# A change to a kernel

A Trainium2 kernel in raw Bass. Each change is traced through the code before it is run; then its result is given, and at the end why.

## The inputs

From the reference program:

~~~python
D_MODEL = 1024
BATCH = 1
SEQ = 2048
DEPTH = 1
DEC_BATCH = 8
DEC_SEQ = 8
PAST_LEN = 2048
PAGE_SIZE = 128
CONV_DIM = 1024
CONV_WIDTH = 3
N_HEADS = 8
N_KV_HEADS = 2
HEAD_DIM = 128
ATT_DIM = N_HEADS * HEAD_DIM
N_IDX_HEADS = 8
IDX_DIM = 64
TOPK_MAX = 256
Q_BLOCK = 128
EPS = 1e-6
NEG_INF = -1e30
kernel_name = "gated_conv_dsa_parallel_hybrid_step"
_drawn_inputs = setup_inputs
def setup_inputs(seed: int = 0) -> dict:
    key = jax.random.key(seed)
    ks = jax.random.split(key, 24)
    f32 = jnp.float32
    n_pages = PAST_LEN // PAGE_SIZE
    n_used = DEC_BATCH * n_pages
    n_phys = n_used + max(1, n_used // 4)
    p_cols = int(sum(_proj_sizes()))
    page_table = jax.random.permutation(ks[0], n_phys)[:n_used].reshape(DEC_BATCH, n_pages).astype(jnp.int32)
    nrm = lambda k, shape, s: jax.random.normal(k, shape, f32) * s
    return {
        "x_prompt": nrm(ks[1], (BATCH, SEQ, D_MODEL), 1.0),
        "x_sample": nrm(ks[2], (DEC_BATCH, DEC_SEQ, D_MODEL), 1.0),
        "c_prompt": nrm(ks[3], (BATCH, D_MODEL), 1.0),
        "c_sample": nrm(ks[4], (DEC_BATCH, D_MODEL), 1.0),
        "cache_k": nrm(ks[5], (DEPTH, n_phys, PAGE_SIZE, N_KV_HEADS, HEAD_DIM), 1.0),
        "cache_v": nrm(ks[6], (DEPTH, n_phys, PAGE_SIZE, N_KV_HEADS, HEAD_DIM), 1.0),
        "cache_kidx": nrm(ks[7], (DEPTH, n_phys, PAGE_SIZE, IDX_DIM), 1.0),
        "state_conv": nrm(ks[8], (DEPTH, DEC_BATCH, CONV_WIDTH - 1, CONV_DIM), 1.0),
        "page_table": page_table,
        "norm_g": 1.0 + nrm(ks[9], (DEPTH, D_MODEL), 0.05),
        "w_mod": nrm(ks[10], (DEPTH, D_MODEL, 3 * D_MODEL), 0.5 * D_MODEL ** -0.5),
        "b_mod": nrm(ks[11], (DEPTH, 3 * D_MODEL), 0.02),
        "w_in": nrm(ks[12], (DEPTH, D_MODEL, p_cols), D_MODEL ** -0.5),
        "conv_w": nrm(ks[13], (DEPTH, CONV_WIDTH, CONV_DIM), CONV_WIDTH ** -0.5),
        "q_norm": 1.0 + nrm(ks[14], (DEPTH, HEAD_DIM), 0.05),
        "k_norm": 1.0 + nrm(ks[15], (DEPTH, HEAD_DIM), 0.05),
        "w_proj_a": nrm(ks[16], (DEPTH, CONV_DIM, D_MODEL), CONV_DIM ** -0.5),
        "w_proj_b": nrm(ks[17], (DEPTH, ATT_DIM, D_MODEL), ATT_DIM ** -0.5),
        "w_out": nrm(ks[18], (DEPTH, D_MODEL, D_MODEL), D_MODEL ** -0.5),
    }
def setup_inputs(seed=0):
    import zlib
    import numpy as np
    out = dict(_drawn_inputs(seed))
    spreads = {}
    factors = {'cache_k': 6.474, 'cache_v': 5.188, 'cache_kidx': 5.534, 'q_norm': 8.0}
    for name, (base, spread) in spreads.items():
        noise = np.random.default_rng([zlib.crc32(name.encode()), seed]).standard_normal(out[name].shape)
        drawn = base * np.exp(spread * noise) if base else spread * noise
        out[name] = __import__('jax').numpy.asarray(drawn.astype(out[name].dtype))
    for name, factor in factors.items():
        out[name] = (out[name] * factor).astype(out[name].dtype)
    return out
~~~

## The kernel

This version passes the check below. Parts that the changes do not touch are left out, as marked.

~~~python
from contextlib import ExitStack
import numpy as np
import concourse.bass as bass
from concourse import mybir
F32, F32R = mybir.dt.float32, mybir.dt.float32r
BF16, F16 = mybir.dt.bfloat16, mybir.dt.float16
U32, I32 = mybir.dt.uint32, mybir.dt.int32
ALU = mybir.AluOpType
ACT = mybir.ActivationFunctionType
AX_X = mybir.AxisListType.X
P = 128
D = 1024
SEQ = 2048
NSEQ, NNEW = 8, 8
PAGE = 128
NPAGES = 16
PAST = NPAGES * PAGE
RUN = PAST // P
PER_PAGE = PAGE // RUN
HEADS, KV, HD = 8, 2, 128
IH, ID = 8, 64
TOPK = 256
EPS = 1e-6
NEG = -1e30
TILE = 512
TILES = SEQ // TILE
BLOCKS = TILE // P
KC = D // P
NS = NSEQ * NNEW
STEPS = 28
ACT_COPIES = 3
LATE_COPIES = SEQ // (2 * P)
SIZES = [("uh", 1024), ("ub", 1024), ("uc", 1024), ("za", 1024), ("q", 1024), ("k", 256), ("v", 256),
         ("qi", 512), ("ki", 64), ("wi", 8), ("zb", 1024), ("ga", 1024), ("gb", 1024)]
OFFSET = {}
_at = 0
for _name, _size in SIZES:
    OFFSET[_name] = _at
    _at += _size
PROJ_A = [("ki", 0)] + [("k", h) for h in range(KV)] + [("v", h) for h in range(KV)] \
    + [("q", h) for h in range(HEADS)] + [("qi", i) for i in range(IH // 2)]
PROJ_B = [(n, f) for f in range(KC) for n in ("uh", "uc", "ub", "za")] \
    + [(n, f) for f in range(KC) for n in ("ga", "pa")] \
    + [("gb", f) for f in range(KC)] + [("zb", f) for f in range(KC)]
# ... lines 45 to 50 stand in the diff
PBANK = {jp: i % 4 for i, jp in enumerate(PRODUCTS)}
class Signal:
    def __init__(self, sem, values, known, by=1):
        self.sem, self.values, self.known, self.by, self.n = sem, values, known, by, 0
    def mark(self, *event):
        self.n += self.by
        self.values[event] = self.n
        return self.sem, self.by
    def at(self, *event):
        return self.sem, self.values[event] if self.known else 1
    def end(self):
        return self.sem, max(self.values.values(), default=1)
def program(nc, ins, outs, plan):
    known = bool(plan)
    ctx = ExitStack()
    def signal(name, by=1):
        return Signal(ctx.enter_context(nc.semaphore(name)), plan.setdefault(name, {}), known, by)
    banks = plan.setdefault("banks", {})
    def bank(*key):
        return banks[key] if known else 4
    base = (nc.sbuf_base + 63) // 64 * 64
    cursor = [base]
    def region(size):
        at = cursor[0]
        cursor[0] += (size + 63) // 64 * 64
        assert cursor[0] <= nc.sbuf_usable_end, (cursor[0], nc.sbuf_usable_end)
        return at
    def at(name, shape, dt, offset):
        return nc.alloc_sbuf_tensor_at(name, shape, dt, offset=offset)
    def own(name, shape, dt=F32):
        size = int(np.prod(shape[1:])) * (2 if dt in (BF16, F16) else 4)
        return at(name, shape, dt, region(size))
    rKT, rV, rKH, rKL = region(16384), region(16384), region(8192), region(8192)
    rH, rW, rB, rM, rS = region(32768), region(24576), region(32768), region(16384), region(32768)
# ... lines 85 to 93 left out
    WR = [at(f"WR{i}", [P, KC, P], F32, rW + 8192 * i) for i in range(3)]
    WLH = [at(f"WLH{i}", [P, 2, KC, P], F32R, rW + 8192 * i) for i in range(3)]
    WL, WH = ([a[:, part] for a in WLH] for part in range(2))
# ... lines 97 to 187 left out
    sKR = [at(f"sKR{i}", [P, RUN, ID], F32, rS + 8192 + 4352 + 8448 + 4096 * i) for i in range(2)]
    sKX = [at(f"sKX{i}", [P, RUN, P], F32, rM + 8192 * i) for i in range(2)]
    sKPH = [at(f"sKPH{i}", [P, TILE], F32R, rS + 8192 + 4352 + 4096 * i) for i in range(2)]
    sKPL = [at(f"sKPL{i}", [P, TILE], F32R, rS + 8192 + 4352 + 2048 + 4096 * i) for i in range(2)]
    sPG = [at(f"sPG{i}", [P, RUN, KV * HD], F32, a) for i, a in enumerate((rH, rH + 16384, rW))]
    sKPT = at("sKPT", [P, PAST], F32, rW + 16384)
    sL = at("sL", [P, PAST + NS], F32, rM)
    sPT = at("sPT", [P, RUN, P], F32, rT)
    sPTN = at("sPTN", [NS, P], F32, rT + 8192)
    sXR = at("sXR", [NS, D], F32, rM + 4096)
    ROWS = at("ROWS", [58, P], F32, rT)
    C9 = at("C9", [9, D], F32, rM + 4096)
    ST16 = at("ST16", [2 * NSEQ, D], F32, rM + 8192)
    SCT = at("SCT", [P, KC, 9], F32, rM + 12288)
    TABLE = own("TABLE", [P, NSEQ], I32)
    PIECE = own("PIECE", [P, 1], I32)
    TABLEF = own("TABLEF", [P, NSEQ])
    PIECEF = own("PIECEF", [P, 1])
    ROW = own("ROW", [P, NSEQ], U32)
    ps = [ctx.enter_context(nc.psum_tensor(f"ps{i}", [P, TILE], F32)) for i in range(8)]
    rows_in = signal("rows_in", 16)
    mw_in = [signal(f"mw_in{i}", 16) for i in range(8)]
    x_in, xs_in = signal("x_in", 16), signal("xs_in", 16)
    biased, conv_t, conv_store, constants_v, xs_mod = (
        signal(n) for n in ("biased", "conv_t", "conv_store", "constants_v", "xs_mod"))
    abs_values = plan.setdefault("abs_values", {})
    PAIRS = range(NSEQ // 2)
    PAGE_USES = [(what, 2 * u + e) for u in PAIRS for what in "kv" for e in range(2)]
    page_slot = lambda *use: PAGE_USES.index(use) % 3
    KEY_GROUPS = [(e, kv, c) for e in range(2) for kv in range(KV) for c in range(4)]
    first_row = lambda e, kv: 64 * e + 32 * kv
    by_slot = lambda row: row.rearrange("t (q i) -> t i q", i=RUN)
    SAMPLE_ITEMS = NSEQ * 4 // 2
# ... lines 221 to 226 stand in the diff
    table_in, table_row, piece, kx_dup = signal("table_in", 16), signal("table_row"), signal("piece"), signal("kx_dup")
    kx_in = [signal(f"kx_in{i}", 16) for i in range(2)]
    pg_in = [signal(f"pg_in{i}", 16) for i in range(3)]
    q_out = [signal(f"q_out{i}", 16) for i in range(2)]
    ma_out = [signal(f"ma_out{i}", 16) for i in range(2)]
    y_out = [signal(f"y_out{i}", 16) for i in range(2)]
    k_out, ki_out, v_out, s_out = (signal(n, 16) for n in ("k_out", "ki_out", "v_out", "s_out"))
    constants = signal("constants")
    dve_step, pool_step, act_step = signal("dve_step"), signal("pool_step"), signal("act_step")
    silu_c, prep_t, prep_c = signal("silu_c"), signal("prep_t"), signal("prep_c")
    mod_mm, mod_row, mod_t, mod_ready = signal("mod_mm"), signal("mod_row"), signal("mod_t"), signal("mod_ready")
    sumsq, var, root_x, xnorm = (signal(n) for n in ("sumsq", "var", "root_x", "xnorm"))
    x_t, x_mod, h_high, h_ready = (signal(n) for n in ("x_t", "x_mod", "h_high", "h_ready"))
    w_high, w_split = signal("w_high"), signal("w_split")
    product, evac = signal("product"), signal("evac")
    s_parts, s_parts_copy = signal("s_parts"), signal("s_parts_copy")
    aux_done, root, kt_ready, w8_ready, a_done = (
        signal(n) for n in ("aux_done", "root", "kt_ready", "w8_ready", "a_done"))
    idx_done, relu, scored, causal, mask = (signal(n) for n in ("idx_done", "relu", "scored", "causal", "mask"))
    kx_t, kx_high, kx_split, s_idx, s_sum, s_score_t = (
        signal(n) for n in ("kx_t", "kx_high", "kx_split", "s_idx", "s_sum", "s_score_t"))
    u_ready, taps, conv, ba_high, ba_ready, gate_mul = (
        signal(n) for n in ("u_ready", "taps", "conv", "ba_high", "ba_ready", "gate_mul"))
    qk, logits, row_max, expd, diag, p_t, p_copy, p_copy_a, pv, rb, rb_copy, attn, attn_z = (
        signal(n) for n in ("qk", "logits", "row_max", "expd", "diag", "p_t", "p_copy", "p_copy_a", "pv", "rb",
                            "rb_copy", "attn", "attn_z"))
    k_high, k_split, k_whole = (signal(n) for n in ("k_high", "k_split", "k_whole"))
    q_high, q_split = signal("q_high"), signal("q_split")
    gb_out, gb_in = signal("gb_out", 16), [signal(f"gb_in{i}", 16) for i in range(2)]
    bb_high, bb_low_pool, bb_low_dve = signal("bb_high"), signal("bb_low_pool"), signal("bb_low_dve")
    bb_ready_at = lambda t, k, p: (bb_low_dve if p == "P" and k % 2 else bb_low_pool).at(t, k if p == "P" else 0, p)
    merged, mg_ready = signal("merged"), signal("mg_ready")
    gated, y_t, y_sum = signal("gated"), signal("y_t"), signal("y_sum")
    s_bx, s_bx_copy, s_kt, s_kt_copy, s_qk, s_logits, s_exp, s_pt, s_pt_copy, s_scaled, s_pv, s_turned, s_attn, s_attn_z = (
        signal(n) for n in ("s_bx", "s_bx_copy", "s_kt", "s_kt_copy", "s_qk", "s_logits", "s_exp", "s_pt",
                            "s_pt_copy", "s_scaled", "s_pv", "s_turned", "s_attn", "s_attn_z"))
# ... lines 263 to 268 stand in the diff
        return [(c, min(TILE, w - c)) for c in range(0, w, TILE)]
    def weights(t, n, f):
        if n in ("pa", "pb", "wo"):
            src, col = ins[{"pa": "w_proj_a", "pb": "w_proj_b", "wo": "w_out"}[n]], f * P
        else:
            src, col = ins["w_in"], OFFSET[n] + f * P
        return src[0].rearrange("(k p) n -> p k n", p=P)[:, :, col:col + P]
    key_quarter = lambda t, f: (f // 4, slice(f % 4 * (t + 1) * P, (f % 4 + 1) * (t + 1) * P))
    key_quarters = lambda n, f: {1: [0, 1], 2: [2, 3], 3: [4], 4: [5], 5: [6], 6: [7]}.get(f, []) if n == "zb" else []
    UNITS = [(b, pr) for b in range(BLOCKS) for pr in range(HEADS // 2)]
    PT_USES = [(t, u, c) for t in range(TILES) for u, (b, pr) in enumerate(UNITS) for c in range((BLOCKS * t + b + 2) // 2)]
    PT_NUMBER = {use: n for n, use in enumerate(PT_USES)}
    p_use = lambda *use: PT_NUMBER[use]
    p_slot = lambda *use: PT_NUMBER[use] % 3
    on_act = lambda t, u, c: c < (LATE_COPIES if late_runs(t, u) else ACT_COPIES)
    p_copied = lambda t, u, c: (p_copy_a if on_act(t, u, c) else p_copy).at(t, u, c)
    def p_free(engine, t, u, c):
        before = p_use(t, u, c) - 3
        if before >= 0 and PT_USES[before][0] == t:
            engine.wait_ge(*pv.at(*PT_USES[before]))
    scores = lambda t: SC0 if t == 0 else SC
    late_blocks = lambda t: (2, 3) if t == TILES - 1 else ()
    late_runs = lambda t, u: [(b, r) for b in late_blocks(t) for r in range(4) if u == 4 * (b - 2) + r]
    index_blocks = lambda t: [b for b in range(BLOCKS) if width(BLOCKS * t + b) > TOPK]
    NORMED = [i for i, (n, f) in enumerate(PROJ_A) if n in ("k", "q")]
    s3 = lambda ap: ap.rearrange("p (s t) -> p s t", s=NSEQ)
    last_part = lambda t: parts(t)[-1]
    block = ctx.enter_context(nc.Block())
    @block.sync
    def _(sp):
        def load_w(j):
            if j >= len(GEMMS):
# ... lines 301 to 307 stand in the diff
            sp.dma_start(MW[f % 8][:, :, :], ins["w_mod"][0].rearrange("(k p) n -> p k n", p=P)[:, :, f * P:f * P + P]
                         ).then_inc(*mw_in[f % 8].mark(f))
        def load_x(t):
            if t:
                sp.wait_ge(*attn_z.at(t - 1, UNITS[-1]))
            sp.dma_start(XN[:, :, :], ins["x_prompt"][0, t * TILE:(t + 1) * TILE].rearrange("(b p) d -> p b d", p=P)
                         ).then_inc(*x_in.mark(t, "P"))
            if t == 0:
                sp.dma_start(sXN[:, :], ins["x_sample"].rearrange("s t d -> (s t) d")).then_inc(*x_in.mark(t, "S"))
        def row(name):
            a = ins[name]
            return a.rearrange("a (k p) -> (a k) p", p=P)
        for a, n, src in ((0, 8, row("norm_g")), (8, 24, row("b_mod")),
                          (32, 24, ins["conv_w"][0].rearrange("w (k p) -> (w k) p", p=P)),
                          (56, 1, ins["q_norm"]), (57, 1, ins["k_norm"])):
            sp.dma_start(ROWS[a:a + n, :], src).then_inc(*rows_in.mark(a))
        sp.dma_start(C9[0:1, :], ins["c_prompt"]).then_inc(*rows_in.mark("c0"))
        sp.dma_start(C9[1:9, :], ins["c_sample"]).then_inc(*rows_in.mark("c1"))
        sp.dma_start(ST16[:, :], ins["state_conv"][0].rearrange("s w d -> (s w) d")).then_inc(*rows_in.mark("all"))
        for f in range(8):
            load_mw(f)
        load_x(0)
        for s in range(NSEQ):
            sp.dma_start(TABLE[:, s:s + 1], ins["page_table"][s].unsqueeze(1).to_broadcast([NPAGES, PER_PAGE]).unsqueeze(2),
                         allow_slow_non_contiguous=True).then_inc(*table_in.mark(s))
        for f in range(8, 16):
            load_mw(f)
        for j in range(3):
            load_w(j)
        for f in range(16, 24):
            load_mw(f)
        def store_a(t, i):
            n, f = PROJ_A[i]
            r = slice(t * TILE, (t + 1) * TILE)
# ... lines 342 to 349 left out
            if n == "v":
                sp.wait_ge(*a_done.at(t, i, "P"))
                sp.dma_start(outs["v_prompt"][0, 0, r, f].rearrange("(b p) d -> p b d", p=P),
                             V[:, BLOCKS * t:BLOCKS * (t + 1), f * HD:(f + 1) * HD]).then_inc(*v_out.mark(t, f))
            if n == "q":
                sp.wait_ge(*a_done.at(t, i, "P"))
                sp.dma_start(q_scratch[t, :, f], QO[f % 2][:, :]).then_inc(*q_out[f % 2].mark(t, f))
            if t == 0 and n in ("k", "v") and f == 1:
                sp.wait_ge(*a_done.at(t, i, "S"))
                name, src = ("k_sample", sKO) if n == "k" else ("v_sample", sV)
                sp.dma_start(outs[name][0].rearrange("s t h d -> (s t) (h d)"), src[:, :]).then_inc(*s_out.mark(n))
            if t == 0 and n == "ki":
                sp.wait_ge(*a_done.at(t, i, "S"))
                sp.dma_start(outs["kidx_sample"][0].rearrange("s t d -> (s t) d"), sKIO[:, :]).then_inc(*s_out.mark(n))
        def load_q(t, u):
            b, pr = UNITS[u]
            if u >= 2:
                sp.wait_ge(*qk.at(t, u - 2))
            elif u == 0:
                sp.wait_ge(*gate_mul.at(t, KC - 1, "P"))
                sp.wait_ge(*ma_out[0].at(t, KC - 2))
                sp.wait_ge(*ma_out[1].at(t, KC - 1))
                sp.wait_ge(*q_out[0].at(t, 6))
                sp.wait_ge(*q_out[1].at(t, 7))
                if t == 0:
                    sp.wait_ge(*s_pv.at(PAIRS[-1], 1))
            sp.dma_start(QU[u % 2][:, :, :], q_scratch[t, :, 2 * pr:2 * pr + 2, b * P:(b + 1) * P]
                         ).then_inc(*q_in[u % 2].mark(t, u))
        def load_gate(t, f):
            sp.dma_start(GB[:, f, :], gb_scratch[t, f]).then_inc(*gb_in[f % 2].mark(t, f))
        def store_y(t, f):
            sp.wait_ge(*y_sum.at(t, f, "P"))
            sp.dma_start(outs["y_prompt"][0, t * TILE:(t + 1) * TILE, f * P:(f + 1) * P].rearrange("(b p) d -> p b d", p=P),
# ... lines 383 to 390 stand in the diff
                store_a(t, i)
            for i in range(len(PROJ_B)):
# ... lines 393 to 398 stand in the diff
                n, f = GEMMS[j - 2][1:]
                if n == "pa":
                    sp.wait_ge(*gate_mul.at(t, f, "P"))
                    sp.dma_start(ma_scratch[t, f], T[3 + f % 2][:, :]).then_inc(*ma_out[f % 2].mark(t, f))
                n, f = GEMMS[j - 1][1:]
                if n == "gb":
                    sp.wait_ge(*evac.at(j - 1, "P"))
                    sp.dma_start(gb_scratch[t, f], GB[:, f, :]).then_inc(*gb_out.mark(t, f))
            for u in range(len(UNITS)):
                if u >= 2 or t == 0:
                    load_q(t, u)
                if (t, u) == (0, 1):
# ... lines 411 to 416 stand in the diff
            if t + 1 < TILES:
                load_x(t + 1)
            j = first + len(PROJ_A) + len(PROJ_B)
            for f in range(KC):
                if f >= 2:
                    sp.wait_ge(*merged.at(t, f - 2, "P"))
                else:
                    sp.wait_ge(*pv.at(t, len(UNITS) - 1))
                    sp.wait_ge(*ma_out[f].at(t, KC - 2 + f))
                sp.dma_start(T[1 + f % 2][:, :], ma_scratch[t, f]).then_inc(*ma_in[f % 2].mark(t, f))
# ... lines 427 to 432 stand in the diff
                else:
                    sp.wait_ge(*merged.at(t, KC - 1, "P"))
                sp.dma_start(XR[f % 2][:, :, :], ins["x_prompt"][0, t * TILE:(t + 1) * TILE, f * P:(f + 1) * P]
                             .rearrange("(b p) d -> p b d", p=P)).then_inc(*xr_in[f % 2].mark(t, f))
                if t == 0 and f == 0:
# ... lines 438 to 443 stand in the diff
                store_y(t, f)
            if t == 0:
                sp.wait_ge(*y_sum.at(t, KC - 1, "S"))
                sp.dma_start(outs["y_sample"].rearrange("s t d -> (s t) d"), sYO[:, :]).then_inc(*s_out.mark("y"))
                sp.wait_ge(*conv_store.at("S"))
                sp.dma_start(outs["conv_sample"][0].rearrange("s w d -> (s w) d"), sCO[:, :]).then_inc(*s_out.mark("conv"))
        sp.wait_ge(*conv_store.at("P"))
        sp.dma_start(outs["conv_prompt"][0, 0], CO[:, :]).then_inc(*s_out.mark("last"))
        for sig in (*q_out, *ma_out, *y_out, k_out, ki_out, v_out, s_out):
            sp.wait_ge(*sig.end())
    @block.scalar
    def _(act):
        def link(ins_):
# ... lines 457 to 463 stand in the diff
        act.activation(C9[:, :], C9[:, :], ACT.Silu).then_inc(*silu_c.mark())
        def norm(t):
            act.wait_ge(*x_in.at(t, last_part(t)))
            for b in range(BLOCKS - 1):
                link(act.activation(JUNK[:, 0:D], XN[:, b, :], ACT.Square, accum_out=SS[:, b:b + 1]))
            b = BLOCKS - 1
            act.activation(JUNK[:, 0:D], XN[:, b, :], ACT.Square, accum_out=SS[:, b:b + 1]).then_inc(*sumsq.mark(t, "P"))
            if t == 0:
                act.wait_ge(*sumsq.at(t, "P"))
                act.activation(JUNK[0:NS, 0:D], sXN[:, :], ACT.Square, accum_out=NEED[0:NS, 0:1]).then_inc(*sumsq.mark(t, "S"))
            for p in parts(t):
                v, r, n = (SV, RT, P) if p == "P" else (NEED[:, 1:2], NEED[:, 2:3], NS)
                act.wait_ge(*var.at(t, p))
                act.activation(r[0:n], v[0:n], ACT.Sqrt).then_inc(*root_x.mark(t, p))
        def modulate(t):
            if t == 0:
                act.wait_ge(*mod_ready.at("AM"))
            for k in range(KC):
                act.wait_ge(*x_t.at(t, k))
                if k >= 2:
                    act.wait_ge(*h_ready.at(t, k - 2, "P"))
                elif t:
                    act.wait_ge(*mg_ready.at(t - 1, KC - 2 + k, "P"))
                act.activation(T[3 + k % 2][:, :], ps[bank("x_t", t, k)][:, :], ACT.Identity,
                               bias=MOD[:, k, 0:1], scale=AM[:, k, 0:1]).then_inc(*x_mod.mark(t, k))
        def parts_out(t, j):
            if t == 0:
                act.wait_ge(*s_parts.at(j))
                act.activation(sRAW[:, :, :].rearrange("p l c -> p (l c)"), ps[bank("parts", j)][:, 0:2 * P], ACT.Copy
                               ).then_inc(*s_parts_copy.mark(j))
        def evac_a(t, i, j):
            parts_out(t, j)
            n, f = PROJ_A[i]
            for p in parts(t):
# ... lines 498 to 502 left out
                elif t and i == 0:
# ... lines 504 to 566 left out
        def evac_b(t, i, j):
            parts_out(t, j)
            n, f = PROJ_B[i]
            for p in parts(t):
# ... lines 571 to 575 left out
                if n == "uh":
                    if f:
                        act.wait_ge(*conv.at(t, f - 1, p))
                    elif p == "P":
                        act.wait_ge(*scored.at(relus[0] - 1))
                    dst = tt[1][:, :]
                elif n == "uc":
                    dst = tt[2][:, :]
                elif n == "ub":
                    dst = tt[3][:, :]
                elif n == "za":
                    dst, func = tt[4][:, :], ACT.Silu
                elif n == "ga":
# ... lines 589 to 593 left out
                elif n == "pa":
# ... lines 595 to 597 left out
                elif n == "zb":
# ... lines 599 to 616 left out
                    act.wait_ge(*s_idx.at(*divmod(n - 2, 4)))
                act.activation(sKPH[n % 2][:, :], ps[bank("kx", s, c)][:, :], ACT.Copy).then_inc(*kx_high.mark(s, c))
        def sample_scores_out():
            for c in range(5):
                act.wait_ge(*s_score_t.at(c))
                src = ps[bank("sst", c)][0:NS, :]
                if c < 4:
                    ins_ = act.activation(by_slot(sSC[:, 0:PAST])[:, 4 * c:4 * c + 4, :], src.rearrange("t (i q) -> t i q", i=4), ACT.Copy)
                else:
                    ins_ = act.activation(sSC[:, PAST:PAST + NS], src[:, 0:NS], ACT.Copy)
                ins_.then_inc(*s_bx_copy.mark("sc", c))
        def block_mask(t, b):
            act.wait_ge(*mask.at(t, b))
            row = scores(t)[:, b, 0:width(BLOCKS * t + b)]
            act.activation(row, row, ACT.Copy, scale=-NEG).then_inc(*biased.mark(t, b))
        def masks(t):
            for b in index_blocks(t):
                if b not in late_blocks(t):
                    block_mask(t, b)
            if t == 0:
                act.wait_ge(*mask.at(t, "S"))
                act.activation(sSC[:, :], sSC[:, :], ACT.Copy, scale=-NEG).then_inc(*biased.mark(t, "S"))
        def sample_mask(u):
            for c in range(5):
                n = TILE if c < 4 else NS
                act.wait_ge(*s_bx.at(u, c))
                act.activation(sBX[:, c * TILE:c * TILE + n], ps[c][:, 0:n], ACT.Copy).then_inc(*s_bx_copy.mark(u, c))
        def sample_attention():
            sample_mask(0)
            for u in PAIRS:
                for m, (e, kv, c) in enumerate(KEY_GROUPS):
                    act.wait_ge(*s_kt.at(u, m))
                    if m >= 4:
                        act.wait_ge(*s_qk.at(u, m - 4))
                    elif u:
                        act.wait_ge(*s_qk.at(u - 1, 12 + m))
                    act.activation(sKPT[:, c * TILE:(c + 1) * TILE], ps[5 + m % 2][:, :], ACT.Copy).then_inc(*s_kt_copy.mark(u, m))
                act.wait_ge(*s_logits.at(u))
                act.activation(sL[:, :], sL[:, :], ACT.Exp, bias=NM[:, 0, 0:1], accum_out=SUM[:, 0, 0:1]).then_inc(*s_exp.mark(u))
                for c in range(5):
                    act.wait_ge(*s_pt.at(u, c))
                    if c < 4:
                        ins_ = act.activation(sPT[:, 4 * c:4 * c + 4, :], ps[5 + c % 2][:, :].rearrange("p (a b) -> p a b", a=4), ACT.Copy)
                    else:
                        ins_ = act.activation(sPTN[:, :], ps[5][0:NS, 0:P], ACT.Copy)
                    ins_.then_inc(*s_pt_copy.mark(u, c))
                if u + 1 in PAIRS:
                    sample_mask(u + 1)
        def key_high(t, f):
            kv, cols = key_quarter(t, f)
            if f == 0:
                act.wait_ge(*gb_out.at(t, KC - 1))
            act.activation(KHIGH[:, kv, cols], KT[:, kv, cols], ACT.Copy).then_inc(*k_high.mark(t, f))
        def query_high(t, u):
            act.wait_ge(*q_in[u % 2].at(t, u))
            act.activation(QHIGH[u % 2][:, :, :], QU[u % 2][:, :, :], ACT.Copy).then_inc(*q_high.mark(t, u))
        def attend(t):
            for u in range(len(UNITS) + 1):
                if u < len(UNITS):
                    w = width(BLOCKS * t + UNITS[u][0])
                    for hh in range(2):
                        act.wait_ge(*row_max.at(t, u, hh))
                        row = LP[:, u % 2, hh, 0:w]
                        ins_ = act.activation(row, row, ACT.Exp, bias=NM[:, u % 2, hh:hh + 1],
                                              accum_out=SUM[:, u % 2, hh:hh + 1])
                        ins_.then_inc(*expd.mark(t, u, hh))
                if u >= 1:
                    v = u - 1
                    act.wait_ge(*rb.at(t, v))
                    if v >= 2:
                        act.wait_ge(*attn.at(t, v - 2))
                    act.activation(RB[v % 2][:, :], ps[6 + v % 2][:, 256:512], ACT.Copy).then_inc(*rb_copy.mark(t, v))
                if u + 2 < len(UNITS):
                    query_high(t, u + 2)
                if t == 0 and u in (4, 5):
                    split_high(AFTER_PAGES[u - 4])
# ... lines 693 to 718 left out
        def evac_c(t, n, f, j):
            parts_out(t, j)
            for p in parts(t):
# ... lines 722 to 728 left out
                elif p == "P":
# ... lines 730 to 740 left out
        for t in range(TILES):
            j = len(GEMMS) // TILES * t
# ... lines 743 to 752 left out
            for i in range(len(PROJ_B)):
# ... lines 754 to 756 left out
                if j + 2 not in AFTER_PAGES:
# ... lines 758 to 780 left out
            for f in range(KC):
                split_high(j + 2)
                evac_c(t, "pb", f, j)
                if f == 4 and t + 1 < TILES:
                    norm(t + 1)
                j += 1
            if t + 1 < TILES:
# ... lines 788 to 802 left out
    def _(pe):
# ... lines 804 to 835 left out
                pe.wait_ge(*mw_in[f % 8].at(f))
                for k in range(KC):
                    ins_ = mm(ps[b][0:9, (f % 4) * P:(f % 4 + 1) * P], SCT[:, k, :], MW[f % 8][:, k, :], k == 0, k == KC - 1)
                ins_.then_inc(*mod_mm.mark(f))
            freed[b] = mod_row.at(g)
        def turn_modulation(g):
            pe.wait_ge(*mod_row.at(g))
            for f in range(4 * g, 4 * g + 4):
                ins_ = turn(ps[7 if f < 16 else 3][:, 9 * f:9 * f + 9], MROW[g % 2][0:9, (f % 4) * P:(f % 4 + 1) * P])
            ins_.then_inc(*mod_t.mark(g))
        for g in range(4):
            modulation(g)
            if g:
                turn_modulation(g - 1)
        turn_modulation(3)
        freed[4] = prep_c.at("rows")
        freed[5] = prep_c.at("c")
        freed[6] = prep_c.at("state")
        freed[7] = mod_ready.at("AM")
        def turn_x(t):
            pe.wait_ge(*xnorm.at(t, last_part(t)))
            for k in range(KC):
                b = aux("x_t", t, k)
                for blk in range(BLOCKS):
                    ins_ = turn(ps[b][:, blk * P:(blk + 1) * P], XN[:, blk, k * P:(k + 1) * P])
                ins_.then_inc(*x_t.mark(t, k))
                freed[b] = x_mod.at(t, k)
            if t == 0:
                b = aux("x_t", t, "S")
                for k in range(KC):
                    ins_ = turn(ps[b][:, k * NS:(k + 1) * NS], sXN[:, k * P:(k + 1) * P])
                ins_.then_inc(*x_t.mark(t, "S"))
                freed[b] = xs_mod.at()
        def operand_ready(t, n, k, p):
# ... lines 870 to 876 stand in the diff
                for k in range(KC):
                    if (n, f) == PROJ_A[0]:
                        pe.wait_ge(*h_ready.at(t, "S"))
                    elif f == 0 and n in ("pa", "pb", "wo"):
                        pe.wait_ge(*operand_ready(t, n, k, "S"))
                    ins_ = mm(ps[b][:, 0:2 * P], operand[:, k, :], WLH[j % 3][:, :, k, :], k == 0, k == KC - 1)
                ins_.then_inc(*s_parts.mark(j))
                freed[b] = s_parts_copy.at(j)
            hi, lo = {"pa": (BAH, BAL), "pb": (BBH, BBL), "wo": (MGH, MGL)}.get(n, (HTH, HTL))
            b = PBANK[j, "P"]
            claim(b)
            for k in range(KC):
                if (n, f) == PROJ_A[0]:
                    pe.wait_ge(*h_ready.at(t, k, "P"))
                elif f == 0 and n in ("pa", "pb", "wo"):
                    pe.wait_ge(*operand_ready(t, n, k, "P"))
                out = ps[b][:, :]
                mm(out, WH[j % 3][:, k, :], hi[:, k, :], k == 0, False)
                mm(out, WH[j % 3][:, k, :], lo[:, k, :], False, False)
                ins_ = mm(out, WL[j % 3][:, k, :], hi[:, k, :], False, k == KC - 1)
            ins_.then_inc(*product.mark(j, "P"))
            freed[b] = evac.at(j, "P")
            if t == 0:
                pe.wait_ge(*s_parts_copy.at(j))
                b = PBANK[j, "S"]
                claim(b)
                mm(ps[b][:, 0:NS], sRAW[:, 0, :], PAIR[:, :], True, False)
                mm(ps[b][:, 0:NS], sRAW[:, 1, :], PAIR[:, :], False, True).then_inc(*product.mark(j, "S"))
                freed[b] = evac.at(j, "S")
        def after_a(t, i, j):
            n, f = PROJ_A[i]
            for p in parts(t):
                m, blocks = (TILE, BLOCKS) if p == "P" else (NS, 1)
# ... lines 910 to 917 left out
                elif n == "v":
# ... lines 919 to 923 left out
                elif n == "ki":
# ... lines 925 to 1145 left out
        for t in range(TILES):
            j = len(GEMMS) // TILES * t
# ... lines 1148 to 1171 left out
            if t + 1 < TILES:
# ... lines 1173 to 1179 left out
            if t in (0, TILES - 1):
# ... lines 1181 to 1188 left out
    def _(dve):
# ... lines 1190 to 1243 left out
        def modulate(t):
            for k in range(KC):
                dve.wait_ge(*x_mod.at(t, k))
                if t and k == 0:
                    dve.wait_ge(*product.at(len(GEMMS) // TILES * t - KC - 1, last_part(t - 1)))
                dve.tensor_copy(HTH[:, k, :], T[3 + k % 2][:, :]).then_inc(*h_high.mark(t, k, "P"))
# ... lines 1250 to 1258 left out
        def item_a(t, i, j):
            n, f = PROJ_A[i]
            for p in parts(t):
# ... lines 1262 to 1290 left out
                elif i in NORMED:
# ... lines 1292 to 1302 left out
                    if n == "k":
# ... lines 1304 to 1306 left out
                        if prompt:
                            if f:
                                dve.wait_ge(*k_out.at(t, f - 1))
                            elif t:
# ... lines 1311 to 1314 left out
                    elif prompt:
# ... lines 1316 to 1319 left out
                elif n == "v":
# ... lines 1321 to 1484 left out
        def attend(t):
            dve.wait_ge(*gate_mul.at(t, KC - 1, "P"))
            dve.wait_ge(*product.at(len(GEMMS) // TILES * t + len(PROJ_A) + len(PROJ_B) - 1, last_part(t)))
# ... lines 1488 to 1516 left out
            dve.tensor_tensor(BBL[:, k, :], BB[:, k, :], BBH[:, k, :].bitcast(F32), ALU.subtract).then_inc(*bb_low_dve.mark(t, k, "P"))
# ... lines 1518 to 1527 left out
                link(dve.tensor_tensor(x, x, T[1 + f % 2][:, :] if p == "P" else sMA[:, f, :], ALU.add))
                dve.tensor_copy((MGH if p == "P" else sMGH)[:, f, :], x).then_inc(*merged.mark(t, f, p))
# ... lines 1530 to 1563 left out
        for t in range(TILES):
            j = len(GEMMS) // TILES * t
            for i in range(len(PROJ_A)):
                item_a(t, i, j)
                j += 1
            weigh(t)
            if t == 0:
                sample_index()
            select(t)
            if t == 0:
                sample_attention()
            attend(t)
            for k in (3, 5, 7):
                attn_low(t, k)
            j += len(PROJ_B)
            for f in range(KC):
                merge(t, f, j)
                if f == 4 and t + 1 < TILES:
                    norm(t + 1)
                j += 1
            if t + 1 < TILES:
                modulate(t + 1)
            for f in range(KC):
                if t == 0:
                    gate_sample(f, j)
                if f:
                    residual(t, f - 1)
                j += 1
            residual(t, KC - 1)
    @block.gpsimd
    def _(pool):
        def link(ins_):
            ins_.then_inc(*pool_step.mark(pool_step.n))
            pool.wait_ge(pool_step.sem, pool_step.n)
        link(pool.memset(ident[:, :], 0.0))
        pool.affine_select(out=ident[:, :], in_=ident[:, :], compare_op=ALU.not_equal, fill=1.0, base=0,
                           pattern=[[-1, P]], channel_multiplier=1).then_inc(*constants.mark("ident"))
        pool.memset(EPSC, EPS)
# ... lines 1602 to 1608 stand in the diff
        def gather(out, cache, s, sig):
            rows = cache.rearrange("n (c r) d -> (n c) (r d)", c=PER_PAGE)
            pool.indirect_dma_start(out, None, rows, bass.IndirectOffsetOnAxis(ap=ROW[:, s:s + 1], axis=0)).then_inc(*sig)
        def gather_index_keys(s):
            if s == 0:
                pool.wait_ge(*table_row.at())
                pool.wait_ge(*mod_mm.at(23))
            if s >= 2:
                pool.wait_ge(*kx_dup.at(s - 2))
            gather(sKR[s % 2][:, :, :].rearrange("p i d -> p (i d)"), ins["cache_kidx"][0], s, kx_in[s % 2].mark(s))
        def gather_pages(n):
            what, s = PAGE_USES[n]
            if n < 3:
                pool.wait_ge(*product.at(AFTER_PAGES[0] - 1, "S"))
            else:
                before, q = PAGE_USES[n - 3]
                pool.wait_ge(*(s_kt.at(q // 2, 8 * (q % 2) + 7) if before == "k" else s_pv.at(q // 2, q % 2)))
            gather(sPG[n % 3][:, :, :].rearrange("p i d -> p (i d)"), ins["cache_" + what][0].rearrange("n p h d -> n p (h d)"),
                   s, pg_in[n % 3].mark(what, s))
        def h_low(t):
            for k in range(KC):
                pool.wait_ge(*h_high.at(t, k, "P"))
                pool.tensor_tensor(HTL[:, k, :], T[3 + k % 2][:, :], HTH[:, k, :].bitcast(F32), ALU.subtract
                                   ).then_inc(*h_ready.mark(t, k, "P"))
            if t == 0:
                pool.wait_ge(*h_high.at(t, "S"))
                pool.tensor_tensor(sHTL[:, :, :], T[0][:, :].rearrange("p (k t) -> p k t", k=KC),
                                   sHTH[:, :, :].bitcast(F32), ALU.subtract).then_inc(*h_ready.mark(t, "S"))
        def fill_future(t):
            for b in range(BLOCKS):
                i = BLOCKS * t + b
                row = scores(t)[:, b, 0:width(i)]
                if b in index_blocks(t):
                    pool.wait_ge(dve_step.sem, abs_values[t, b] if known else 1)
                else:
                    link(pool.memset(row, 0.0))
                pool.affine_select(out=row[:, i * P:], in_=row[:, i * P:], compare_op=ALU.is_ge, fill=NEG, base=0,
                                   pattern=[[-1, P]], channel_multiplier=1).then_inc(*causal.mark(t, b))
            if t == 0:
                pool.wait_ge(dve_step.sem, abs_values[t, "S"] if known else 1)
                new = sSC[:, PAST:PAST + NS]
                v = new.rearrange("p (s t) -> p s t", s=NSEQ)
                link(pool.affine_select(out=new, in_=new, compare_op=ALU.is_ge, fill=NEG, base=0, pattern=[[-1, NS]],
                                        channel_multiplier=1))
                pool.affine_select(out=v, in_=v, compare_op=ALU.is_ge, fill=NEG, base=NNEW - 1, pattern=[[NNEW, NSEQ], [0, NNEW]],
                                   channel_multiplier=-1).then_inc(*causal.mark(t, "S"))
            causal.values[t,] = causal.n
        def conv_input(f, j):
            for p in parts(t):
                pool.wait_ge(*evac.at(j, p))
                if f:
# ... lines 1660 to 1690 left out
                pool.tensor_tensor(x if p == "P" else sMA[:, f, :], x, g, ALU.mult).then_inc(*gate_mul.mark(t, f, p))
# ... lines 1692 to 1718 left out
            pool.tensor_tensor(BBL[:, k, :], BB[:, k, :], BBH[:, k, :].bitcast(F32), ALU.subtract).then_inc(*bb_low_pool.mark(t, k, "P"))
# ... lines 1720 to 1732 left out
        for t in range(TILES):
            j = len(GEMMS) // TILES * t
# ... lines 1735 to 1737 left out
            for i in range(len(PROJ_B)):
# ... lines 1739 to 1741 left out
                if j + 2 not in AFTER_PAGES:
# ... lines 1743 to 1769 left out
            for u in range(len(UNITS)):
                if u + 2 < len(UNITS):
                    query_low(t, u + 2)
                if t == 0 and u in (4, 5):
                    split_low(AFTER_PAGES[u - 4])
                if u:
                    attn_gate(t, u - 1)
                if u == len(UNITS) - 2 and t + 1 < TILES:
# ... lines 1778 to 1789 left out
            if t + 1 < TILES:
# ... lines 1791 to 1795 left out
_INS = ["x_prompt", "x_sample", "c_prompt", "c_sample", "cache_k", "cache_v", "cache_kidx", "state_conv", "page_table",
        "norm_g", "w_mod", "b_mod", "w_in", "conv_w", "q_norm", "k_norm", "w_proj_a", "w_proj_b", "w_out"]
# ... lines 1798 to 1801 left out
def declare(nc, arrays):
    ins = {n: nc.dram_tensor("in_" + n, a.shape, mybir.dt.from_np(a.dtype), kind="ExternalInput").ap() for n, a in arrays.items()}
    outs = {n: nc.dram_tensor("out_" + n, shape, F32, kind="ExternalOutput").ap() for n, shape in _OUTS}
# ... lines 1805 to 1816 left out
~~~

## The check

Each version is built for the chip and then run in the instruction-level simulator with its race detector on. The run must end, and the outputs must be finite and agree with the reference within bounds. A version can fail by a data race, a semaphore race, a deadlock, NaN or inf, wrong values, a read of memory that it has not written, or a refusal by the build. The simulator fills memory that was never written with NaN and refuses most reads of bytes that still belong to an earlier tile.

## Change 1, to the kernel above

~~~diff
--- before.py
+++ after.py
@@ -45,6 +45,7 @@
 OUT_B = [("pb", f) for f in range(KC)]
 OUT_Y = [("wo", f) for f in range(KC)]
 GEMMS = [(t, n, f) for t in range(TILES) for n, f in PROJ_A + PROJ_B + OUT_B + OUT_Y]
+WEIGHTS = len(GEMMS) // TILES
 def parts(t):
     return ("P", "S") if t == 0 else ("P",)
 PRODUCTS = [(j, p) for j, (t, n, f) in enumerate(GEMMS) for p in parts(t)]
@@ -221,6 +222,7 @@
     sample_groups = lambda i: [divmod(n, 4) for n in (2 * i, 2 * i + 1)] if 0 <= i < SAMPLE_ITEMS else []
     AFTER_PAGES = range(len(PROJ_A) + len(PROJ_B), len(PROJ_A) + len(PROJ_B) + 3)
     w_in_ = [signal(f"w_in{i}", 16) for i in range(3)]
+    w_out = [signal(f"w_out{i}", 16) for i in range(3)]
     q_in = [signal(f"q_in{i}", 16) for i in range(2)]
     ma_in = [signal(f"ma_in{i}", 16) for i in range(2)]
     xr_in = [signal(f"xr_in{i}", 16) for i in range(2)]
@@ -263,6 +265,7 @@
     q_scratch = nc.dram_tensor("q_scratch", [TILES, P, HEADS, TILE], F32).ap()
     gb_scratch = nc.dram_tensor("gb_scratch", [TILES, KC, P, TILE], F32).ap()
     ma_scratch = nc.dram_tensor("ma_scratch", [TILES, KC, P, TILE], F32).ap()
+    w_scratch = nc.dram_tensor("w_scratch", [WEIGHTS, P, 2 * KC * P], F32R).ap()
     def width(i):
         return (i + 1) * P
     def pieces(w):
@@ -301,7 +304,21 @@
                 return
             if j >= 3:
                 sp.wait_ge(*product.at(j - 3, last_part(GEMMS[j - 3][0])))
-            sp.dma_start(WR[j % 3][:, :, :], weights(*GEMMS[j])).then_inc(*w_in_[j % 3].mark(j))
+                if j - 3 < WEIGHTS:
+                    sp.wait_ge(*w_out[j % 3].at(j - 3))
+            if j < WEIGHTS:
+                sp.dma_start(WR[j % 3][:, :, :], weights(*GEMMS[j])).then_inc(*w_in_[j % 3].mark(j))
+            else:
+                i = j % WEIGHTS
+                if j < 2 * WEIGHTS:
+                    sp.wait_ge(*w_out[i % 3].at(i))
+                sp.dma_start(WLH[j % 3][:, :, :, :].rearrange("p l k n -> p (l k n)"), w_scratch[i]
+                             ).then_inc(*w_in_[j % 3].mark(j))
+        def store_w(j):
+            if j < WEIGHTS:
+                sp.wait_ge(*w_split.at(j))
+                sp.dma_start(w_scratch[j], WLH[j % 3][:, :, :, :].rearrange("p l k n -> p (l k n)")
+                             ).then_inc(*w_out[j % 3].mark(j))
         def load_mw(f):
             if f >= 8:
                 sp.wait_ge(*mod_mm.at(f - 8))
@@ -383,8 +400,12 @@
                          YO[f % 2][:, :, :]).then_inc(*y_out[f % 2].mark(t, f))
         for t in range(TILES):
             first = t * (len(GEMMS) // TILES)
+            if t == 0:
+                store_w(0)
+                store_w(1)
             for i in range(len(PROJ_A)):
                 load_w(first + i + 3)
+                store_w(first + i + 2)
                 if i >= 3:
                     store_a(t, i - 3)
             for i in range(len(PROJ_A) - 3, len(PROJ_A)):
@@ -393,6 +414,8 @@
                 j = first + len(PROJ_A) + i
                 if j + 3 not in AFTER_PAGES:
                     load_w(j + 3)
+                if j + 2 not in AFTER_PAGES:
+                    store_w(j + 2)
                 if t and i == len(PROJ_B) - 4:
                     load_q(t, 0)
                     load_q(t, 1)
@@ -411,6 +434,9 @@
                     sp.wait_ge(*s_turned.at(PAIRS[-1]))
                     for j in AFTER_PAGES:
                         load_w(j)
+            if t == 0:
+                store_w(AFTER_PAGES[0])
+                store_w(AFTER_PAGES[1])
             sp.wait_ge(*(k_whole.at(t) if t + 1 < TILES else qk.at(t, len(UNITS) - 1)))
             load_gate(t, 0)
             load_gate(t, 1)
@@ -427,6 +453,7 @@
                 if f >= 2:
                     load_gate(t, f)
                 load_w(j + f + 3)
+                store_w(j + f + 2)
             for f in range(KC):
                 if f >= 2:
                     sp.wait_ge(*y_sum.at(t, f - 2, "P"))
@@ -438,6 +465,7 @@
                     sp.wait_ge(*bb_ready_at(t, KC - 1, "P"))
                     sp.dma_start(sXR[:, :], ins["x_sample"].rearrange("s t d -> (s t) d")).then_inc(*xs_in.mark())
                 load_w(j + KC + f + 3)
+                store_w(j + KC + f + 2)
                 if f >= 2:
                     store_y(t, f - 2)
             for f in range(KC - 2, KC):
@@ -457,7 +485,7 @@
             ins_.then_inc(*act_step.mark(act_step.n))
             act.wait_ge(act_step.sem, act_step.n)
         def split_high(j):
-            if j < len(GEMMS):
+            if j < WEIGHTS:
                 act.wait_ge(*w_in_[j % 3].at(j))
                 act.activation(WH[j % 3][:, :, :], WR[j % 3][:, :, :], ACT.Copy).then_inc(*w_high.mark(j))
         act.wait_ge(*rows_in.at("all"))
@@ -870,7 +898,7 @@
             return bb_ready_at(t, k, p) if n == "pb" else {"pa": ba_ready, "wo": mg_ready}[n].at(t, k, p)
         def products(j):
             t, n, f = GEMMS[j]
-            pe.wait_ge(*w_split.at(j))
+            pe.wait_ge(*(w_split.at(j) if t == 0 else w_in_[j % 3].at(j)))
             if t == 0:
                 operand = {"pa": sBA, "pb": sBB2, "wo": sMG}.get(n, sHT)
                 b = aux("parts", j)
@@ -1602,7 +1630,7 @@
         pool.iota(PIECE[:, :], [[0, 1]], base=0, channel_multiplier=1).then_inc(*piece.mark())
         pool.memset(ones[:, :], 1.0).then_inc(*constants.mark("all"))
         def split_low(j):
-            if j < len(GEMMS):
+            if j < WEIGHTS:
                 pool.wait_ge(*w_high.at(j))
                 pool.tensor_tensor(WL[j % 3][:, :, :], WR[j % 3][:, :, :], WH[j % 3][:, :, :].bitcast(F32), ALU.subtract
                                    ).then_inc(*w_split.mark(j))
~~~

### Trace

1. The hunks, in order.
   - `WEIGHTS = len(GEMMS) // TILES` is added.
   - Three semaphores `w_out0..2` are added, stepping by 16.
   - DRAM tensor `w_scratch` is added, `[WEIGHTS, P, 2*KC*P]`, dtype F32R.
   - `load_w` gains a wait on `w_out` and, from `j = WEIGHTS` on, a load of `WLH[j % 3]` from `w_scratch`. `store_w` writes `WLH[j % 3]` to `w_scratch[j]`.
   - Calls of `store_w` are placed in the sync program: before and in the PROJ_A loop, in PROJ_B, after the attention units, in OUT_B and in OUT_Y.
   - `split_high` and `split_low` run only for `j < WEIGHTS`.
   - `products` waits on `w_in_` instead of `w_split` for `t > 0`.

2. Counts. PROJ_A has 1+2+2+8+4 = 17 items, PROJ_B has 32+16+8+8 = 64, OUT_B has 8 and OUT_Y has 8. So `WEIGHTS` = 97 and `len(GEMMS)` = 388. `AFTER_PAGES` is 81, 82, 83. `w_scratch` has 2*8*128 = 2048 elements per partition, which matches `WLH` `[P, 2, 8, 128]` flattened. `w_scratch[i]` is `[128, 2048]`, so the shapes agree.

3. Do the stored bytes have the right layout? `WR[i]` is at `rW + 8192*i` with 4096 bytes. `WLH[i]` has the same start and 8192 bytes, with part 0 as `WL` and part 1 as `WH`. `split_high` reads `WR` and writes `WH`; `split_low` then writes `WL` over `WR` and marks `w_split`. The store waits on `w_split.at(j)`, so both halves are final. That closes in order.

4. Is every stored weight issued before its wait? At t=0 `store_w(0)` and `store_w(1)` come first, then item i issues `load_w(i+3)`, which waits `w_out` for i, and `store_w(i+2)`. Trip 0 waits store 0, already issued. Trip 16 loads 19, waits 16 (issued in trip 14), then stores 18. In PROJ_B, j=78 skips load 81 and stores 80; j=79, 80 store nothing. Loads 81 to 83 wait stores 78 to 80, all issued. After the units, stores 81 and 82 wait splits made at u = 4 and 5. In OUT_B f=0, load 84 waits product 81 and store 81, then store 83 waits split 83, made by `split_high(j + 2)`. OUT_Y f=5 loads 97, waiting store 94 (issued at f=3), and stores 96. No cycle appears in the printed lines.

5. Do slot numbers mix between tiles? 97 % 3 = 1, so j=97 loads slot 1 from entry i=0, whose store counted on `w_out[0]`. The code uses `w_out[i % 3].at(i)`, value 16, the right semaphore. For j >= 194 there is no such wait, but the sync queue already waited all 97 during j = 97..193. Closed by program order after those waits.

6. Could a semaphore be met by mixed increments? Store j+3 follows the wait on store j through `load_w(j + 3)`, so one store per `w_out` is in flight. On `w_in_[1]`, load 97 follows `product.at(94)`, which followed load 94's completion through the splits. PE at t > 0 waits `w_in_[j % 3].at(j)`, and load j+3 waits `product.at(j)`. Each wait is unambiguous. The named signals total roughly 140, below the 256 on the core, of which some are reserved.

7. Are the new DMA operands legal on the sync queue? The store is `sp.dma_start(w_scratch[j], WLH[j % 3]...)`: source F32R, destination F32R. The load is `sp.dma_start(WLH[j % 3]..., w_scratch[i])`, again F32R to F32R, with no `bitcast(F32)` on either side. Equal dtypes suggest a plain copy. The Trainium skill, in "DMA: Bandwidth & Descriptors", states that a float32r source is read as float32, so a float32r destination always casts, that a casting DMA is only possible from GpSimd, and that this is enforced at build time. Both transfers are issued from `sp`, a hardware descriptor queue.

8. Does the passing code have such a transfer already? Among others, the printed sync DMAs write `WR`, `MW`, `XN`, `QU`, `GB`, `T`, `XR` and scratch tensors declared F32; `WR` is F32 by its declaration. The F32R views are filled by `activation`, `tensor_copy` or `tensor_tensor`. No printed passing DMA has an F32R destination, so nothing there shows that it is accepted. The first `store_w(0)` meets the rule as the program is traced, before any simulation.

9. Does the new store race with other users of `rW`? `sPG[2]` is at `rW`, 16 rows * 256 * 4 = 16384 bytes, covering slots 0 and 1. `gather_pages(2)`, use `("v", 0)`, waits only `product.at(80, "S")`. Stores 78 (slot 0) and 79 (slot 1) read those bytes. Product 80 depends on load 80, which waited store 77, not 78 or 79. The first waits on stores 78 and 79 are in `load_w(81)` and `load_w(82)`, after `s_turned`. So the page gather may overwrite bytes that store 79 still reads. Likewise `sKPT` at `rW + 16384` is slot 2, read by store 80, and the printed ACT waits for it (`s_kt`, `s_qk`) name no `w_out`. The same page says completion is not FIFO per issuing engine. This is a data race, if the kernel builds.

10. Other places: with the splits skipped for t > 0, `split_high` and `split_low` return without marks, and the only printed waits on `w_high` and `w_split` are for j < 97. A left-out wait cannot be judged.

11. Weighing. Two faults stand. The float32r destination on the sync queue is certain and is met when the kernel is built. The unordered gather over store 79 would only be met in the simulator. The forecast is a refusal by the build; should the builder let the copy through, a data race on `rW` is the next expected failure.

Verdict before the run: the build refuses it (chance of passing: 4 in 100).

### Result

The version was refused by the build.

~~~text
ValueError: only gpsimd can initiate dmas that cast (dtypes that differ, or float32r to float32r), but attempted to cast in_=AP(tensor=SBTensorHandle(name='WLH0_61', shape=VecI64([128, 2, 8, 128]), dtype=dt.float32r, base_partition=0, manual_sbuf_range=(98432, 106624), manual_base_name='WLH0', donated_from=None), offset=0, ap=[[2048, 128], [1, 2048]], const_val=None, runtime_checks=(), dep_tracking_offset=None) to out=AP(tensor=DRamTensorHandle(name='w_scratch', shape=VecI64([97, 128, 2048]), dtype=dt.float32r, base_partition=0, manual_sbuf_range=None, manual_base_name=None, donated_from=None), offset=0, ap=[[2048, 128], [1, 2048]], const_val=None, runtime_checks=(), dep_tracking_offset=None)
  line 1840, in kernel: program(draft, *declare(draft, arrays), plan)
  line 300, in program: @block.sync
  line 404, in _: store_w(0)
  line 320, in store_w: sp.dma_start(w_scratch[j], WLH[j % 3][:, :, :, :].rearrange("p l k n -> p (l k n)")
~~~

## Trying a fix

Step 7 found this: `store_w(0)` issues from `sp` a copy of `WLH0` into `w_scratch`, float32r on both sides. Both transfers need F32 views of the same bytes, as does the scratch. Step 9's unordered reads by stores 79 and 80 are closed too.

~~~diff
--- before.py
+++ after.py
@@ -266,5 +266,5 @@
     gb_scratch = nc.dram_tensor("gb_scratch", [TILES, KC, P, TILE], F32).ap()
     ma_scratch = nc.dram_tensor("ma_scratch", [TILES, KC, P, TILE], F32).ap()
-    w_scratch = nc.dram_tensor("w_scratch", [WEIGHTS, P, 2 * KC * P], F32R).ap()
+    w_scratch = nc.dram_tensor("w_scratch", [WEIGHTS, P, 2 * KC * P], F32).ap()
     def width(i):
         return (i + 1) * P
@@ -313,10 +313,10 @@
                 if j < 2 * WEIGHTS:
                     sp.wait_ge(*w_out[i % 3].at(i))
-                sp.dma_start(WLH[j % 3][:, :, :, :].rearrange("p l k n -> p (l k n)"), w_scratch[i]
+                sp.dma_start(WLH[j % 3][:, :, :, :].rearrange("p l k n -> p (l k n)").bitcast(F32), w_scratch[i]
                              ).then_inc(*w_in_[j % 3].mark(j))
         def store_w(j):
             if j < WEIGHTS:
                 sp.wait_ge(*w_split.at(j))
-                sp.dma_start(w_scratch[j], WLH[j % 3][:, :, :, :].rearrange("p l k n -> p (l k n)")
+                sp.dma_start(w_scratch[j], WLH[j % 3][:, :, :, :].rearrange("p l k n -> p (l k n)").bitcast(F32)
                              ).then_inc(*w_out[j % 3].mark(j))
         def load_mw(f):
@@ -672,4 +672,5 @@
         def sample_attention():
             sample_mask(0)
+            act.wait_ge(*w_out[(AFTER_PAGES[0] - 1) % 3].at(AFTER_PAGES[0] - 1))
             for u in PAIRS:
                 for m, (e, kv, c) in enumerate(KEY_GROUPS):
@@ -1649,4 +1650,7 @@
             if n < 3:
                 pool.wait_ge(*product.at(AFTER_PAGES[0] - 1, "S"))
+                if n == 2:
+                    for j in (AFTER_PAGES[0] - 3, AFTER_PAGES[0] - 2):
+                        pool.wait_ge(*w_out[j % 3].at(j))
             else:
                 before, q = PAGE_USES[n - 3]
~~~

With F32 on both sides neither sync transfer casts, and the stored words are already rounded. The new waits put page slot 2 behind stores 78 and 79 and `sKPT` behind store 80; the next store on each semaphore follows those counts, and all three are issued without needing the sample attention. Remaining risks are a build rule on float32r operands filled through an F32 view, and a cycle through left-out waits now that `store_w` delays `store_a`. Chance of passing: 72 in 100.

The patched version passed the check.

The run confirms that F32 views make both transfers acceptable to the build and that no wait forms a cycle; the patched version was not run on a chip. The patch cures the fault for the check and keeps the spill and reload. It gives up the overlap of the slot 2 gather with store 79, and of the first `sKPT` write with store 80; what follows these waits on the gpsimd and scalar queues is held by them too. No run tested those waits alone, so their need is unproven.

## Why change 1 failed

The deciding rule is that only gpsimd may start a casting DMA, and that float32r to float32r counts as casting. It comes from the build's own message, and the Trainium skill, "DMA: Bandwidth & Descriptors", agrees. Before the change the weights came in through `WR`, declared F32, and `split_high` and `split_low` wrote the F32R halves on compute engines, so no DMA touched the F32R view of these bytes.

On a chip. The build refuses this version, so no program exists and nothing reaches a chip.

The trace in hindsight. The forecast was right. Step 7 decided it. The message settles the doubt in steps 7 and 8 about whether equal float32r dtypes count as a cast. Step 8's claim about passing DMAs rests partly on left-out declarations, such as those of `XN`, `GB` and `T`.

Step 9's second fault was never run alone. By the printed code, store 79 reads bytes under `sPG[2]`, and store 80 those under `sKPT`, with no printed wait between. The patched version orders them: `gather_pages` waits for stores 78 and 79 when `n == 2`, and `sample_attention` on the scalar engine waits for store 80. For step 4, the patched version ran to its end, so neither the printed nor the left-out lines hold a cycle with `store_w` in place. The pass likewise bears out step 10's reading of the skipped splits in the patched version, left-out waits included.

To carry over. When a change moves a float32r tile by a DMA that an engine other than gpsimd starts, check the dtype of both sides of each transfer, since float32r to float32r counts as a cast. Where the change adds a store of the tile, check also that every later write to the tile's bytes, under any name, is ordered after that store.
